# A change to a kernel

A Trainium2 kernel in raw Bass for eight cores. Each change is traced through the code before it is run; then its result is given, and at the end why.

## The inputs

From the reference program:

~~~python
D_MODEL = 1024
BATCH = 8
SEQ = 4096
DEPTH = 2
N_MIXERS = 2
D_FF = 2816
NORM_EPS = 1e-6
GLA_HEADS = 4
GLA_DK = D_MODEL // 2
GLA_DV = D_MODEL
GLA_HEAD_K = GLA_DK // GLA_HEADS
GLA_HEAD_V = GLA_DV // GLA_HEADS
GLA_GATE_RANK = 16
GLA_TAU = 16.0
GLA_CHUNK = 64
GLA_IN = 2 * GLA_DK + 2 * GLA_DV + GLA_GATE_RANK
DIFF_HEADS = 8
DIFF_HEAD_DIM = D_MODEL // (2 * DIFF_HEADS)
DIFF_V_DIM = 2 * DIFF_HEAD_DIM
DIFF_IN = 3 * D_MODEL
Q_BLOCK = 128
kernel_name = "hybrid_gla_diffattn_macaron"
def setup_inputs(seed: int = 0) -> dict:
    key = jax.random.key(seed)
    ks = iter(jax.random.split(key, 64))
    def w(shape, fan_in):
        return jax.random.normal(next(ks), shape, jnp.float32) * (fan_in ** -0.5)
    def gain(n):
        return 1.0 + 0.02 * jax.random.normal(next(ks), (n,), jnp.float32)
    def small(shape, s):
        return s * jax.random.normal(next(ks), shape, jnp.float32)
    inp = {"x": jax.random.normal(next(ks), (BATCH, SEQ, D_MODEL), jnp.float32)}
    inp["l0_norm_ffn1"] = gain(D_MODEL)
    inp["l0_ffn1_w_in"] = w((D_MODEL, 2 * D_FF), D_MODEL)
    inp["l0_ffn1_w_down"] = w((D_FF, D_MODEL), D_FF)
    inp["l0_norm_mix"] = gain(D_MODEL)
    inp["l0_gla_w_in"] = w((D_MODEL, GLA_IN), D_MODEL)
    inp["l0_gla_w_gate2"] = w((GLA_GATE_RANK, GLA_DK), GLA_GATE_RANK)
    inp["l0_gla_b_gate2"] = small((GLA_DK,), 0.1)
    inp["l0_gla_norm_out"] = gain(GLA_HEAD_V)
    inp["l0_gla_w_out"] = w((GLA_DV, D_MODEL), GLA_DV)
    inp["l0_norm_ffn2"] = gain(D_MODEL)
    inp["l0_ffn2_w_in"] = w((D_MODEL, 2 * D_FF), D_MODEL)
    inp["l0_ffn2_w_down"] = w((D_FF, D_MODEL), D_FF)
    inp["l1_norm_ffn1"] = gain(D_MODEL)
    inp["l1_ffn1_w_in"] = w((D_MODEL, 2 * D_FF), D_MODEL)
    inp["l1_ffn1_w_down"] = w((D_FF, D_MODEL), D_FF)
    inp["l1_norm_mix"] = gain(D_MODEL)
    inp["l1_diff_w_in"] = w((D_MODEL, DIFF_IN), D_MODEL)
    inp["l1_diff_lambda_q1"] = small((DIFF_HEAD_DIM,), 0.1)
    inp["l1_diff_lambda_k1"] = small((DIFF_HEAD_DIM,), 0.1)
    inp["l1_diff_lambda_q2"] = small((DIFF_HEAD_DIM,), 0.1)
    inp["l1_diff_lambda_k2"] = small((DIFF_HEAD_DIM,), 0.1)
    inp["l1_diff_norm_out"] = gain(DIFF_V_DIM)
    inp["l1_diff_w_out"] = w((D_MODEL, D_MODEL), D_MODEL)
    inp["l1_norm_ffn2"] = gain(D_MODEL)
    inp["l1_ffn2_w_in"] = w((D_MODEL, 2 * D_FF), D_MODEL)
    inp["l1_ffn2_w_down"] = w((D_FF, D_MODEL), D_FF)
    inp["final_norm"] = gain(D_MODEL)
    return inp
~~~

## The kernel

This version passes the check below. Parts that the changes do not touch are left out, as marked.

~~~python
import numpy as np
import ml_dtypes
from collections import Counter
from contextlib import ExitStack
import concourse.bass as bass
import concourse.mybir as mybir
from concourse.bass_utils import run_bass_kernel_spmd
F32 = mybir.dt.float32
BF16 = mybir.dt.bfloat16
ALU = mybir.AluOpType
AF = mybir.ActivationFunctionType
D = 1024
# ... lines 13 to 16 left out
TT = 512
NS = TT // 128
NT = SEQ // TT
# ... lines 20 to 48 left out
class Tl:
    def __init__(self, name, dsem=None):
        self.name = name
        self.w = None
        self.r = []
        self.dsem = dsem
        self.dead = False
        self.wt = 0.0
        self.rt = 0.0
        self.weng = None
        self.qr = []
        self.qw = []
        self.open = False
    def idle(self):
        return not (self.qr or self.qw or self.open)
class K:
    def __init__(self, nc, stack, dry):
# ... lines 66 to 76 left out
        self.ninst = 0
        self.dcnt = {}
        self.live = []
        self.dfree = 0.0
        self.rows = False
        self.train = []
    def new_sem(self, name):
        self.nsem += 1
        if self.dry:
            return None
        return self.stack.enter_context(self.nc.semaphore(f"s_{name}_{self.nsem}"))
    def dsem(self, name):
        key = ("dma", name, self.nsem)
        self.semof[key] = self.new_sem("d" + name)
        self.dcnt[key] = 0
        return key
    def tile(self, name, dma=False):
        t = Tl(name)
        if dma:
            t.dsem = self.dsem(name)
        return t
    def view(self, name, lo, hi, dsem=None):
        t = Tl(name, dsem)
        t.lo, t.hi = lo, hi
        pend = {}
        for o in list(self.live):
            if o.lo < hi and lo < o.hi:
                if not o.idle():
                    raise RuntimeError(f"view {name} over {o.name} in use")
                for d in ([o.w] if o.w else []) + o.r:
                    if pend.get(d[0], 0) < d[1]:
                        pend[d[0]] = d[1]
# ... lines 109 to 114 stand in the diff
    def area_idle(self, lo, hi):
        return all(o.idle() for o in self.live if o.lo < hi and lo < o.hi)
    def _deps(self, eng, reads, writes):
        deps = {}
        for t in list(reads) + list(writes):
            if t.dead:
                raise RuntimeError(f"use of retired view {t.name}")
        def add(d):
            if d is None:
                return
            key, c = d
            if deps.get(key, 0) < c:
                deps[key] = c
        for t in reads:
            add(t.w)
        for t in writes:
            add(t.w)
            for d in t.r:
                add(d)
        return deps
    def _wait(self, eng, deps):
        for key, c in deps.items():
            if eng.ordered and key[0] == eng.name:
                continue
            if eng.known.get(key, 0) >= c:
                continue
            if key[0] != "dma":
                src = self.engs[key[0]]
                if key == src.key and c > src.count:
                    raise RuntimeError(f"wait on unissued inc: {eng.name} waits {key} {c} > {src.count}")
            if not self.dry:
                eng.h.wait_ge(self.semof[key], c)
            self.nwaits += 1
            eng.known[key] = c
            if key[0] != "dma":
# ... lines 150 to 154 left out
    def op(self, eng, fn, reads=(), writes=(), inc=True, us=0.2, rows=False):
# ... lines 156 to 158 left out
        st = eng.t
        for t in reads:
            if t.wt > st:
                st = t.wt
        for t in writes:
            if t.rt > st:
                st = t.rt
            if t.wt > st and not (eng.ordered and t.weng is eng):
                st = t.wt
        eng.t = st + us
        eng.busy += us
        vis = eng.t + eng.lat
        for t in reads:
            if vis > t.rt:
                t.rt = vis
        for t in writes:
            t.wt = vis
# ... lines 176 to 193 left out
        if not self.dry:
            for t in reads:
                t.r.append(my)
# ... lines 197 to 199 left out
    def dma(self, q, dst, src, pairs, us, train=False):
        assert dst.dsem is not None
        srcs = [] if src is None else (list(src) if isinstance(src, (list, tuple)) else [src])
        st = max([q.t] + [s.wt for s in srcs] + [dst.wt, dst.rt])
        ahead = self.train[-IN_FLIGHT] if train and len(self.train) >= IN_FLIGHT else None
        if ahead is not None:
            st = max(st, ahead[0])
        q.t = st + (0.6 if q is self.pool else 0.35 if q is self.act else 0.1)
        self.dfree = max(self.dfree, q.t) + us
        land = self.dfree + (CAST_LAT if q is self.pool else DMA_LAT)
        for s in srcs:
            s.rt = max(s.rt, land)
        dst.wt = land
        dst.weng = None
        if train:
            self.train.append([land, None, q.t])
        if self.dry:
            return
        deps = self._deps(q, srcs, [dst])
        if ahead is not None and deps.get(ahead[1][0], 0) < ahead[1][1]:
            deps[ahead[1][0]] = ahead[1][1]
        self._wait(q, deps)
        sem = self.semof[dst.dsem]
        for o, i in pairs():
            q.h.dma_start(out=o, in_=i).then_inc(sem, 16)
            self.dcnt[dst.dsem] += 16
        my = (dst.dsem, self.dcnt[dst.dsem])
        for t in srcs:
            t.r.append(my)
        dst.w = my
        dst.r = []
        if train:
            self.train[-1][1] = my
# ... lines 233 to 236 left out
        self.eng, self.body, self.reads, self.writes = eng, body, reads, writes
        self.prio, self.seq, self.guard, self.bank = prio, seq, guard, bank
class Req:
    __slots__ = ("reads", "writes", "guard", "bank", "slots", "ctl", "alt")
    def __init__(self, reads=(), writes=(), guard=None, bank=False, slots=(), ctl=False, alt=None):
        self.reads, self.writes, self.guard = reads, writes, guard
        self.bank, self.slots, self.ctl, self.alt = bank, slots, ctl, alt
class Stream:
    def __init__(self, gen, prio, wait=0.0):
        self.gen, self.prio, self.wait = gen, prio, wait
# ... lines 247 to 256 left out
class Sched:
# ... lines 258 to 267 left out
    def post(self, eng, body, reads=(), writes=(), prio=5, guard=None, bank=False, lazy=None):
        self.seq += 1
        o = Op(eng, body, tuple(reads), tuple(writes), prio, self.seq, guard, bank, lazy)
        for t in o.reads:
            t.qr.append(o)
        for t in o.writes:
            t.qw.append(o)
        eng.ops.append(o)
        return o
    def hold(self, t):
        self.seq += 1
        o = Op(None, None, (), (t,), 0, self.seq, None, False, None)
        t.qw.append(o)
# ... lines 281 to 284 left out
    def op_ready(self, o):
# ... lines 286 to 295 left out
        for t in o.reads:
# ... lines 297 to 299 left out
            if t.wt > r:
                r = t.wt
        for t in o.writes:
# ... lines 303 to 308 left out
            if t.wt > r:
                r = t.wt
            if t.rt > r:
                r = t.rt
# ... lines 313 to 319 left out
    def req_ready(self, q):
# ... lines 321 to 329 left out
        for t in q.reads:
            if t.qw:
                return None
            if t.wt > r:
                r = t.wt
        for t in q.writes:
            if t.qw or t.qr or t.open:
                return None
            if t.rt > r:
                r = t.rt
            if t.wt > r and t.weng is not self.k.pe:
                r = t.wt
# ... lines 342 to 351 left out
    def best(self, e):
        cands = []
        for o in e.ops:
            r = self.op_ready(o)
            if r is not None:
                cands.append((r, o.prio, o.seq, o, None))
        if e is self.k.pe:
            for n, s in enumerate(self.streams):
# ... lines 360 to 362 left out
                if r is not None:
                    cands.append((r, s.prio, n, None, s))
                if s.req.alt is not None:
                    r = self.req_ready(s.req.alt)
                    if r is not None:
                        cands.append((r, LAST, n, None, s))
        if not cands:
            return None
        st = max(e.t, min(c[0] for c in cands))
        lim = st + 0.02
        cands = [c for c in cands if c[0] <= lim + (c[4].wait if c[4] and c[1] is not LAST else 0.0)]
        c = min(cands, key=lambda c: (c[1], c[0] + self.nudge(), c[2])) if len(cands) > 1 else cands[0]
        return max(st, c[0]), c
    def poll(self):
        again = True
        while again:
            again = False
            for s in list(self.streams):
# ... lines 381 to 386 left out
    def run(self):
        k = self.k
        while True:
# ... lines 390 to 397 left out
            _, e, (r, prio, n, o, s) = pick
# ... lines 399 to 419 left out
NKV = 6
# ... lines 421 to 431 left out
KVW = 512 + 4 * 130
# ... lines 433 to 438 left out
A_QT = 0
A_KV = A_QT + 8 * TT * 2
A_PT = A_KV + NKV * KVW * 2
# ... lines 442 to 452 left out
def ffn_slots(fi, part):
    b = fi * W_FFN
    return list(range(b, b + 22)) if part == "gu" else list(range(b + 22, b + 34))
def build_nc():
    wseq = program(None, None)[0]
    best = None
    for variant in range(24):
        nxt, t, _ = program(None, wseq, variant)
        if best is None or t < best[0]:
            best = (t, wseq, variant, nxt)
    _, _, variant, wseq = best
    for _ in range(2):
        nxt, t, _ = program(None, wseq, variant)
# ... lines 466 to 473 left out
def program(nc, wseq, variant=0):
# ... lines 475 to 477 left out
    PE, ACT, DVE, POOL, SP = k.pe, k.act, k.dve, k.pool, k.sp
    sc = Sched(k, variant)
    post = sc.post
# ... lines 481 to 487 left out
        def rearrange(self, p, **kw):
            return self
    fake = Fake()
    def din(name, shape, dt=F32):
        if dry:
            return fake
        return nc.dram_tensor(name, list(shape), dt, kind="ExternalInput").ap()
# ... lines 495 to 507 left out
    kvc = fake if dry else nc.dram_tensor("kvc", [8, NT, 128, KVW], BF16).ap()
    def sb(name, shape, dt):
        if dry:
            return fake
        return stack.enter_context(nc.sbuf_tensor("sb_" + name, list(shape), dt))
    ident = sb("ident", [128, 128], BF16); t_ident = k.tile("ident", dma=True)
    trib = sb("trib", [128, 128], BF16); t_trib = k.tile("trib", dma=True)
    mask = sb("mask", [128, 128], BF16); t_mask = k.tile("mask", dma=True)
    norms = sb("norms", [128, 7, KC], F32); t_norms = k.tile("norms", dma=True)
    wg2b = sb("wg2b", [17, GLA_DK], BF16); t_wg2b = k.tile("wg2b", dma=True)
    ggout = sb("ggout", [128, 256], F32); t_ggout = k.tile("ggout", dma=True)
    dgout = sb("dgout", [128, 128], F32); t_dgout = k.tile("dgout", dma=True)
    lams = sb("lams", [128, 8], F32); t_lams = k.tile("lams")
    gf = sb("gf", [128, D], F32); t_gf = k.tile("gf", dma=True)
    xt = sb("xt", [128, 2, NS, D], F32)
    t_xt = [[k.tile(f"xt{p}_{s}", dma=True) for s in range(NS)] for p in range(2)]
    hT = sb("hT", [128, 2, KC, TT], BF16)
    t_hT = [[k.tile(f"hT{p}_{s}") for s in range(NS)] for p in range(2)]
    wring = [sb(f"wring{i}", [128, SLOT], BF16) for i in range(NRING)]
    t_wring = [k.tile(f"wring{i}", dma=True) for i in range(NRING)]
# ... lines 528 to 532 left out
    xin = sb("xin", [128, D], F32); t_xin = k.tile("xin", dma=True)
# ... lines 534 to 538 left out
    t_ssq = [[k.tile(f"ssq{p}_{s}") for s in range(NS)] for p in range(2)]
    rstd = sb("rstd", [128, 2, NS], F32)
    t_rstd = [[k.tile(f"rstd{p}_{s}") for s in range(NS)] for p in range(2)]
# ... lines 542 to 545 left out
    t_dec = [[k.tile(f"dec{p}_{s}") for s in range(NS)] for p in range(2)]
    sml = [sb(f"sml{i}", [128, 32], F32) for i in range(2)]
    t_sml = [[k.tile(f"sml{i}_{j}") for j in range(3)] for i in range(2)]
# ... lines 549 to 553 left out
    def carve(p, lo, nbytes, dt, pattern=None, **kw):
        lo += p * WB
        ap = work[:, lo // 2:(lo + nbytes) // 2]
        if dt == F32:
            ap = ap.bitcast(F32)
        if pattern:
            ap = ap.rearrange(pattern, **kw)
        return ap
    def view(p, name, lo, hi, dsem=None):
        return k.view(name, p * WB + lo, p * WB + hi, dsem)
    def settled(p, lo, hi):
        return Req(guard=lambda: k.area_idle(p * WB + lo, p * WB + hi), ctl=True)
    psall = fake if dry else stack.enter_context(nc.psum_tensor("ps_all", [128, 8, 512], F32))
    bank = [psall[:, i, :] for i in range(8)]
    t_bank = [k.tile(f"bank{i}") for i in range(8)]
    def bank_bf(i):
        return bank[i].bitcast(BF16).rearrange("p (a b) -> p a b", a=KC)
    lock = {"own": None}
    ALL, LOW = tuple(range(8)), (0, 1)
    def pick_bank():
        bi, bt = None, 0.0
        for i in (ALL if lock["own"] is None else LOW):
# ... lines 576 to 578 left out
            v = t.rt if t.weng is PE else max(t.wt, t.rt)
# ... lines 580 to 582 left out
    def pick_group(most, until):
        c = []
        for i in (ALL if lock["own"] is None else LOW)[1:]:
            t = t_bank[i]
            if not (t.open or t.qr or t.qw):
                c.append((t.rt if t.weng is PE else max(t.wt, t.rt), i))
# ... lines 589 to 594 left out
        t_bank[b].open = True
    def closed(b):
        t_bank[b].open = False
    R_EPS_D, R_EPS_GLA, R_EPS_DIFF = D * EPS, 256 * EPS, 128 * EPS
    def load(dst, t, src, us, prio=5, q=None, after=()):
        post(q or SP, lambda: k.dma(q or SP, t, after, lambda: [(dst, src)], us), reads=after, writes=[t], prio=prio)
    def load_x(t, s, after=()):
        p = t % 2
        r0 = t * TT + s * 128
        post(SP, lambda: k.dma(SP, t_xt[p][s], after, lambda: [(xt[:, p, s, :], x_d[r0:r0 + 128, :])], 1.65),
# ... lines 605 to 617 left out
    def dve(fn, reads=(), writes=(), us=0.2, prio=5, guard=None):
        post(DVE, lambda: k.op(DVE, fn, reads, writes, us=us), reads, writes, prio, guard)
    def act_(fn, reads=(), writes=(), us=0.2, prio=5):
        post(ACT, lambda: k.op(ACT, fn, reads, writes, us=us), reads, writes, prio)
    def pool(fn, reads=(), writes=(), us=0.2, prio=5):
# ... lines 623 to 625 left out
    def scale_const(ap, t, v, us=0.3, prio=6):
# ... lines 627 to 660 left out
    def ring_load(key, i):
# ... lines 662 to 670 left out
        else:
# ... lines 672 to 686 left out
            ts = Tl(f"scr{sid}", wst_sem[i])
# ... lines 688 to 730 left out
        post(ACT, body, [t_xt[p][s]], [t_junk, t_ssq[p][s]], prio=4)
# ... lines 732 to 745 left out
        post(POOL, body, [t_ssq[p][s], t_cst], [t_ssq[p][s], t_rstd[p][s]], prio=1)
    def post_tr(src_fn, t_src, p, s, n_idx, hold):
        t_src = t_src if isinstance(t_src, list) else [t_src]
        def body(b):
            pt = bank_bf(b)
            for kc in range(KC):
                k.op(PE, lambda: nc.tensor.transpose(pt[:, kc, :], src_fn(kc), ident[:]),
                     reads=t_src + [t_ident], writes=[t_bank[b]], inc=(kc == KC - 1), us=MM128)
# ... lines 754 to 763 left out
        post(PE, body, t_src + [t_ident], (), prio=(0, 0), bank=True)
    def post_norm(p, s, n_idx, src=None):
        post_rstd(p, s)
        src, t_src = src or (xt[:, p, s, :], t_xt[p][s])
        hold = sc.hold(t_hT[p][s])
        def body():
            free = [i for i in range(NHB) if t_hb[i].idle()]
            i = min(free, key=lambda i: t_hb[i].rt)
            k.op(DVE, lambda: nc.vector.tensor_scalar(out=hb[i][:], in0=src,
                                                      scalar1=rstd[:, p, s:s + 1], scalar2=None, op0=ALU.mult),
                 reads=[t_rstd[p][s], t_src], writes=[t_hb[i]], us=0.76)
            post_tr(lambda kc: hb[i][:, kc * 128:(kc + 1) * 128], t_hb[i], p, s, n_idx, hold)
        post(DVE, body, [t_rstd[p][s], t_src], (), prio=3,
# ... lines 777 to 783 left out
    def early_norm(t, s):
        p = t % 2
        r0 = t * TT + s * 128
        post(SP, lambda: k.dma(SP, t_xin, None, lambda: [(xin[:], x_d[r0:r0 + 128, :])], 1.65),
             writes=[t_xin], prio=2)
        for of in range(2):
# ... lines 790 to 793 left out
            post(ACT, body, [t_xin], [t_junk, t_ssq[p][s]], prio=4)
        post_rstd(p, s)
        def body():
            free = [i for i in range(NHB) if t_hb[i].idle()]
            i = min(free, key=lambda i: t_hb[i].rt)
# ... lines 799 to 803 left out
        post(DVE, body, [t_rstd[p][s], t_xin], (), prio=3, guard=lambda: any(t.idle() for t in t_hb))
    def early_place(t):
        p = t % 2
        for s in range(NS):
# ... lines 808 to 810 left out
            post_tr(lambda kc, i=i: hb[i][:, kc * 128:(kc + 1) * 128], t_hb[i], p, s, 0, sc.hold(t_hT[p][s]))
        early[t] = True
    normed = Counter()
    out_sems = [[k.dsem(f"out{p}_{s}") for s in range(NS)] for p in range(2)]
    last_out = []
    def pipe_done(t, s, of, n_idx):
# ... lines 817 to 830 left out
        t_out = Tl(f"o{t}_{s}", out_sems[p][s])
        post(SP, lambda: k.dma(SP, t_out, t_xt[p][s], lambda: [(out_d[r0:r0 + 128, :], xt[:, p, s, :])], 1.65),
             reads=[t_xt[p][s]], writes=[t_out], prio=4)
        last_out.append(t_out)
        if t + 2 < NT:
            load_x(t + 2, s)
    def next_th():
        free = [i for i in range(NTH) if not t_th[i].open]
        return min(free, key=lambda i: (len(t_th[i].qr) + len(t_th[i].qw), t_th[i].rt))
    def ev_gate(b, lo=0, n=TT):
        q = next_th()
        tv = th[q][:, 0:n]
        act_(lambda: nc.scalar.activation(out=tv, in_=bank[b][:, lo:lo + n], func=AF.Tanh, scale=0.5),
             reads=[t_bank[b]], writes=[t_th[q], t_bank[b]], us=0.17 + n / 1200.0, prio=1)
        dve(lambda: nc.vector.scalar_tensor_tensor(out=tv, in0=tv, scalar=1.0, in1=bank[b][:, lo:lo + n],
# ... lines 846 to 849 left out
    def whole(t):
        return dict(lo=0, n=TT, area=t % 2, base=0, key=lambda sid: wkey(t, sid), ss=range(NS),
                    parts=((0, 256), (256, 128), (384, 128)))
    def half(t, g):
        tag = t + 200 if g == 0 else t
        return dict(lo=256 * g, n=256, area=(t + 1 - g) % 2, base=FFN_BYTES if g == 0 else 0,
                    key=lambda sid: (tag, sid), ss=(2 * g, 2 * g + 1),
                    parts=((256 * g, 128), (256 * g + 128, 128)))
    def ffn_gu(t, fi, f):
        p, lo0, n0, area, base = t % 2, f["lo"], f["n"], f["area"], f["base"]
        size = NHC * n0 * 2
        yield settled(area, base, base + size)
        act = f["act"] = carve(area, base, size, BF16, "p (c t) -> p c t", c=NHC)
        t_act = f["t_act"] = [view(area, f"act{c}", base + c * n0 * 2, base + (c + 1) * n0 * 2) for c in range(NHC)]
        slots = ffn_slots(fi, "gu")
        src = t_hT[p][lo0 // 128:(lo0 + n0) // 128]
        def mm(b, i, u, kc, lo, n):
            w = wring[i][:].rearrange("p (kc c) -> p kc c", kc=KC)
            k.op(PE, lambda: nc.tensor.matmul(bank[b][:, lo:lo + n], lhsT=w[:, kc, u * 128:(u + 1) * 128],
                                              rhs=hT[:, p, kc, lo:lo + n], start=(kc == 0), stop=(kc == KC - 1)),
                 reads=[t_wring[i]] + t_hT[p][lo // 128:(lo + n) // 128], writes=[t_bank[b]], inc=(kc == KC - 1),
# ... lines 871 to 885 left out
        bs = yield Req(reads=src[0:f["parts"][0][1] // 128], slots=(f["key"](slots[0]),), bank=4)
        for b in bs:
            opened(b)
        for lo, n in f["parts"]:
            for (c, u), b in zip(units, bs):
                key = f["key"](slots[c])
                yield Req(reads=t_hT[p][lo // 128:(lo + n) // 128], slots=(key,) if lo == lo0 else ())
                i = take(key)
                for kc in range(KC):
                    mm(b, i, u, kc, lo, n)
                if lo + n == lo0 + n0:
                    evict(c, u, b)
        for c, u in units[len(bs):]:
# ... lines 899 to 901 left out
            b = yield Req(reads=src, slots=(key,), bank=True)
            i = take(key)
            opened(b)
            for kc in range(4):
                mm(b, i, u, kc, lo0, n0)
            yield Req()
            for kc in range(4, 8):
                mm(b, i, u, kc, lo0, n0)
            evict(c, u, b)
    def ffn_down(t, fi, n_idx, f):
# ... lines 912 to 914 left out
        for of in range(2):
            for s in f["ss"]:
                b = None
                c0 = s * 128 - f["lo"]
# ... lines 919 to 944 left out
    def feat_unit(t, key, cc, b, kcs=range(KC)):
        p = t % 2
        i = take(key)
        w = wring[i][:].rearrange("p (kc c) -> p kc c", kc=KC)
        for kc in kcs:
            k.op(PE, lambda: nc.tensor.matmul(bank[b][:], lhsT=w[:, kc, cc * 128:(cc + 1) * 128],
                                              rhs=hT[:, p, kc, :], start=(kc == 0), stop=(kc == KC - 1)),
                 reads=[t_wring[i]] + t_hT[p], writes=[t_bank[b]], inc=(kc == KC - 1), us=MM512)
# ... lines 953 to 965 left out
    def tok_proj(t, sids, consumer, passes=None, ok=None):
        p = t % 2
        for hf, ss, tag in passes or [(hf, range(NS), None) for hf in range(2)]:
            keys = [wkey(t, sids[2 * hf + j]) if tag is None else (tag, sids[2 * hf + j]) for j in range(2)]
            for s in ss:
# ... lines 971 to 973 left out
                for kc in range(KC):
                    if kc == 4:
                        yield Req(slots=(keys[1],))
                    if kc % 4 == 0:
                        i = take(keys[kc // 4])
                    k.op(PE, lambda: nc.tensor.matmul(bank[b][:], lhsT=hT[:, p, kc, s * 128:(s + 1) * 128],
                                                      rhs=wring[i][:, (kc % 4) * 512:(kc % 4 + 1) * 512],
                                                      start=(kc == 0), stop=(kc == KC - 1)),
                         reads=[t_wring[i], t_hT[p][s]], writes=[t_bank[b]], inc=(kc == KC - 1), us=MM512)
                consumer(hf, s, b)
# ... lines 984 to 986 left out
    def out_proj(t, sids, n_idx, ok, gs=None):
        p = t % 2
        def cons(hf, s, b):
            dve(lambda: nc.vector.tensor_tensor(out=xt[:, p, s, hf * 512:(hf + 1) * 512], in0=bank[b][:],
                                                in1=xt[:, p, s, hf * 512:(hf + 1) * 512], op=ALU.add),
                reads=[t_bank[b], t_xt[p][s]], writes=[t_xt[p][s], t_bank[b]], us=0.69, prio=0)
            pipe_done(t, s, hf, n_idx)
        passes = None
        if gs:
            passes = [(hf, (2 * g, 2 * g + 1), t + 100 * g) for g in gs for hf in range(2)]
        yield from tok_proj(t, sids, cons, passes, ok)
    gst = {}
    def gate_pre(t):
# ... lines 1000 to 1002 left out
        sph = [carve(p, P + i * 1024, 1024, BF16) for i in range(NS)]
        t_sph = [view(p, f"sph{i}", P + i * 1024, P + (i + 1) * 1024) for i in range(NS)]
        spl = [carve(p, P + 4096 + i * 1024, 1024, BF16) for i in range(NS)]
        t_spl = [view(p, f"spl{i}", P + 4096 + i * 1024, P + 4096 + (i + 1) * 1024) for i in range(NS)]
        spf, t_spf = carve(p, P + 8192, 2048, F32), view(p, "spf", P + 8192, P + 10240)
        glr, t_glr = carve(p, P + 10240, 1024, BF16), view(p, "glr", P + 10240, P + 11264)
        g = gst[t] = dict(sph=sph, t_sph=t_sph, spl=spl, t_spl=t_spl, a=0, b=0, v=0, r=0, o=0, fin=0, tr=0)
        dve(lambda: nc.vector.memset(glr[0:17, :], 1.0), writes=[t_glr], us=0.55)
        key = wkey(t, W_GLA)
        for s in range(NS):
# ... lines 1013 to 1016 left out
            w = wring[i][:, 0:KC * GLA_R].rearrange("p (kc c) -> p kc c", kc=KC)
            for kc in range(KC):
                k.op(PE, lambda: nc.tensor.matmul(bank[b][0:16, 0:128], lhsT=w[:, kc, :], rhs=hT[:, p, kc, sl],
                                                  start=(kc == 0), stop=(kc == KC - 1)),
                     reads=[t_wring[i], t_hT[p][s]], writes=[t_bank[b]], inc=(kc == KC - 1), us=MM128)
# ... lines 1022 to 1029 left out
            def chain(s=s, b=b):
                act_(lambda: nc.scalar.activation(out=spf[:], in_=bank[b][:], func=AF.Exp, scale=-1.0),
                     reads=[t_bank[b]], writes=[t_spf, t_bank[b]], us=0.6, prio=1)
                act_(lambda: nc.scalar.activation(out=spf[:], in_=spf[:], func=AF.Ln, bias=cst[:, 5:6]),
# ... lines 1034 to 1040 left out
    def gate_sum(t, Eb, t_Eb, Ei, t_Ei):
        p = t % 2
        g = gst[t]
        for s in range(NS):
# ... lines 1045 to 1056 left out
            def exps(s=s, bT=bT, b=b):
                act_(lambda: nc.scalar.activation(out=Eb[:, :, s * 128:(s + 1) * 128], in_=bT, func=AF.Exp),
                     reads=[t_bank[b]], writes=t_Eb + [t_bank[b]], us=0.6, prio=1)
                act_(lambda: nc.scalar.activation(out=Ei[:, :, s * 128:(s + 1) * 128], in_=bT, func=AF.Exp,
# ... lines 1061 to 1066 left out
    def gla_proj(t):
# ... lines 1068 to 1070 left out
        Eb = carve(p, G_E, 8192, F32, "p (h t) -> p h t", h=4)
        t_Eb = [view(p, f"Eb{h}", G_E + h * 2048, G_E + (h + 1) * 2048) for h in range(4)]
        Ei = carve(p, G_E + 8192, 8192, F32, "p (h t) -> p h t", h=4)
        t_Ei = [view(p, f"Ei{h}", G_E + 8192 + h * 2048, G_E + 8192 + (h + 1) * 2048) for h in range(4)]
        sc.streams.append(Stream(gate_sum(t, Eb, t_Eb, Ei, t_Ei), (1, 2 + t)))
# ... lines 1076 to 1094 left out
        qd = carve(p, G_Q, 4096, BF16, "p (h t) -> p h t", h=4)
        t_qd = [view(p, f"qd{h}", G_Q + h * 1024, G_Q + (h + 1) * 1024) for h in range(4)]
        ki = carve(p, G_K, 4096, BF16, "p (h t) -> p h t", h=4)
# ... lines 1098 to 1103 left out
        g.update(qd=qd, t_qd=t_qd, ki=ki, t_ki=t_ki)
        sc.streams.append(Stream(gla_core(t), (1, 2 + t)))
        sc.streams.append(Stream(gla_fin(t), (1, 2 + t)))
        yield settled(p, G_E, G_E + 16384)
        vv = carve(p, G_E, 8192, BF16, "p (s c) -> p s c", s=NS)
        t_vv = [[view(p, f"vv{s}_{h}", G_E + s * 2048 + h * 1024, G_E + s * 2048 + (h + 1) * 1024) for h in range(2)]
                for s in range(NS)]
        sr = carve(p, G_E + 8192, 8192, BF16, "p (s c) -> p s c", s=NS)
        t_sr = [[view(p, f"sr{s}_{h}", G_E + 8192 + s * 2048 + h * 1024, G_E + 8192 + s * 2048 + (h + 1) * 1024)
                 for h in range(2)] for s in range(NS)]
        g.update(vv=vv, t_vv=t_vv, sr=sr, t_sr=t_sr)
        def v_cons(hf, s, b):
            g["v"] += 1
            dve(lambda: nc.vector.tensor_copy(out=vv[:, s, hf * 512:(hf + 1) * 512], in_=bank[b][:]),
                reads=[t_bank[b]], writes=[t_vv[s][hf], t_bank[b]], us=0.69, prio=0)
        def r_cons(hf, s, b):
            g["r"] += 1
            q = ev_gate(b)
            dve(lambda: nc.vector.tensor_tensor(
                out=sr[:, s, hf * 512:(hf + 1) * 512].rearrange("p (h c) -> p h c", h=2),
                in0=th[q][:].rearrange("p (h c) -> p h c", h=2),
                in1=ggout[:].unsqueeze(1).to_broadcast([128, 2, 256]), op=ALU.mult),
                reads=[t_th[q], t_ggout], writes=[t_sr[s][hf]], us=0.69, prio=3)
        yield from tok_proj(t, [W_GLA + 5 + j for j in range(4)], v_cons)
        yield from tok_proj(t, [W_GLA + 9 + j for j in range(4)], r_cons)
    def gla_core(t):
# ... lines 1130 to 1134 left out
        kt = [carve(p, C + i * 1024, 1024, BF16) for i in range(2)]
        t_kt = [view(p, f"kt{i}", C + i * 1024, C + (i + 1) * 1024) for i in range(2)]
        attm = [carve(p, C + 2048 + i * 1024, 1024, BF16, "p (h t) -> p h t", h=4) for i in range(2)]
        t_attm = [view(p, f"attm{i}", C + 2048 + i * 1024, C + 2048 + (i + 1) * 1024) for i in range(2)]
        g["osb"] = osb = [carve(p, C + 4096 + i * 2048, 2048, F32, "p (h v) -> p h v", h=2) for i in range(3)]
        g["t_osb"] = t_osb = [view(p, f"gosb{i}", C + 4096 + i * 2048, C + 4096 + (i + 1) * 2048) for i in range(3)]
        def S1(s):
# ... lines 1142 to 1158 left out
            act_(lambda: nc.scalar.copy(out=kt[am][:].rearrange("p (h d) -> p h d", h=4), in_=pt[:, 0:4, :]),
                 reads=[t_bank[b2]], writes=[t_kt[am], t_bank[b2]], us=0.59, prio=1)
        def S2(s):
            sl = slice(s * 128, (s + 1) * 128)
            am = s % 2
            for j in range(2):
# ... lines 1165 to 1178 left out
                def cp(o=osb[n % 3], to=t_osb[n % 3], b=b, ob=ob):
                    if lock["own"] is None:
                        act_(lambda: nc.scalar.copy(out=o[:], in_=ob), reads=[t_bank[b]], writes=[to, t_bank[b]],
# ... lines 1182 to 1211 left out
    def gla_fin(t):
        p = t % 2
        g = gst[t]
        for n in range(2 * NS):
# ... lines 1216 to 1218 left out
            def norm(s=s, j=j, osb=osb, to=to, m=gsm[n % 2], tm=t_gsm[n % 2]):
                for h in range(2):
                    def sq(h=h):
                        act_(lambda: nc.scalar.activation(out=junk[:, 0:256], in_=osb[:, h, :],
# ... lines 1223 to 1225 left out
                post(POOL, lambda: rstd_ops(m[:, 4:6], m[:, 0:2], R_EPS_GLA, 2, tm, tm, 0.71),
                     [tm, t_cst], [tm], prio=1)
                for h in range(2):
                    def fin(h=h):
                        o = sr[:, s, j * 512 + h * 256:j * 512 + (h + 1) * 256]
                        dve(lambda: nc.vector.scalar_tensor_tensor(out=o, in0=osb[:, h, :], scalar=m[:, 4 + h:5 + h],
                                                                   in1=o, op0=ALU.mult, op1=ALU.mult),
                            reads=[to, tm, t_sr[s][j]], writes=[t_sr[s][j]], us=0.45, prio=1)
                    fin()
            norm()
            g["fin"] += 1
            if j == 1:
                def tr(s=s):
                    hold = sc.hold(t_hT[p][s])
                    post_tr(lambda kc: sr[:, s, kc * 128:(kc + 1) * 128], t_sr[s], p, s, None, hold)
                tr()
                g["tr"] += 1
    kst_sem = [[k.dsem(f"kst{p}_{i}") for i in range(8)] for p in range(2)]
    vst_sem = [[[k.dsem(f"vst{p}_{i}_{h}") for h in range(4)] for i in range(2)] for p in range(2)]
    kv_sem = [[k.dsem(f"kv{p}_{i}") for i in range(NKV)] for p in range(2)]
    t_kc, t_vc = {}, {}
    ast = {}
    def diff_proj(t):
        p = t % 2
        yield settled(p, 0, ATT_BYTES)
        qT = carve(p, A_QT, 8 * TT * 2, BF16, "p (h t) -> p h t", h=8)
        t_qT = [view(p, f"qT{h}", A_QT + h * TT * 2, A_QT + (h + 1) * TT * 2) for h in range(8)]
        VB = 4 * 4 * 130 * 2
        vst = [carve(p, A_PT + i * VB, VB, BF16, "p (h s c) -> p h s c", h=4, s=4) for i in range(2)]
        vst_flat = [carve(p, A_PT + i * VB, VB, BF16, "p (h c) -> p h c", h=4) for i in range(2)]
        t_vst = [view(p, f"vst{i}", A_PT + i * VB, A_PT + (i + 1) * VB) for i in range(2)]
        kv = [carve(p, A_KV + i * KVW * 2, KVW * 2, BF16) for i in range(NKV)]
        t_kv = [view(p, f"kv{i}", A_KV + i * KVW * 2, A_KV + (i + 1) * KVW * 2, dsem=kv_sem[p][i])
# ... lines 1259 to 1265 stand in the diff
                if (h, b) not in t_kc or (h, b) not in t_vc:
                    break
                n = st["ld"] % NKV
                st["ld"] += 1
                def go(n=n, h=h, b=b):
                    k.dma(SP, t_kv[n], [t_kc[h, b], t_vc[h, b]], lambda: [(kv[n][:, :], kvc[h, b, :, :])], 1.1)
                post(SP, go, [t_kc[h, b], t_vc[h, b]], [t_kv[n]], prio=2)
        kv_issue()
        ast[t] = dict(qT=qT, t_qT=t_qT, kv=kv, t_kv=t_kv, its=its, st=st, kv_issue=kv_issue)
        for i in range(2):
# ... lines 1276 to 1287 stand in the diff
                        post(ACT, lambda: k.dma(ACT, tv, t_vst[hf],
                                               lambda: [(kvc[h, t, :, 512:KVW], vst_flat[hf][:, hh, :])], 0.7),
                             [t_vst[hf]], [tv], prio=2)
                    st_()
        def q_cons(c, b):
            st["q"] += 1
# ... lines 1294 to 1299 stand in the diff
            post(ACT, lambda: k.dma(ACT, tk, t_qT[c], lambda: [(kvc[c, t, :, 0:512], qT[:, c, :])], 0.7),
                 [t_qT[c]], [tk], prio=2)
            kv_issue()
        yield from tok_proj(t, [W_DIFF + 8 + j for j in range(4)], v_cons)
        yield from feat_proj(t, [W_DIFF + 4 + j for j in range(4)], k_cons)
        ast[t]["kids"] = Stream(attention(t), (1, 2))
        sc.streams.append(ast[t]["kids"])
        yield from feat_proj(t, [W_DIFF + j for j in range(4)], q_cons)
    def att_its(t):
        its = []
        for g in range(2):
            for h in range(8):
                u = []
                for b in range(t + 1):
                    if b < t:
                        prs = [(0, False), (2, False)]
                    else:
                        prs = [(0, True)] if g == 0 else [(0, False), (2, True)]
                    for n, (kb, dg) in enumerate(prs):
                        u.append(dict(g=g, h=h, b=b, kb=kb, diag=dg, kvf=(n == 0), kvl=(n == len(prs) - 1),
                                      first=False, last=False))
                u[0]["first"] = True
                u[-1]["last"] = True
                its += u
        return its
    def attention(t):
        p = t % 2
        a = ast[t]
        qT, t_qT, kv, t_kv, its, st = a["qT"], a["t_qT"], a["kv"], a["t_kv"], a["its"], a["st"]
        yield settled(p, A_PT, ATT_BYTES)
        yield Req(guard=lambda: lock["own"] is None and st["ld"] > 0 and st["q"] > 0, ctl=True)
        me = ("att", t)
        lock["own"] = me
        pT = [carve(p, A_PT + i * 2048, 2048, BF16, "p (m q) -> p m q", m=2) for i in range(3)]
        t_pT = [view(p, f"pT{i}", A_PT + i * 2048, A_PT + (i + 1) * 2048) for i in range(3)]
        osb = [carve(p, A_OSB + i * 2080, 2080, F32, "p (j m c) -> p j m c", j=2, m=2) for i in range(2)]
        t_osb = [view(p, f"osb{i}", A_OSB + i * 2080, A_OSB + (i + 1) * 2080) for i in range(2)]
        og = carve(p, A_OG, 4096, BF16, "p (j c) -> p j c", j=2)
# ... lines 1338 to 1342 left out
        def exps(n):
# ... lines 1344 to 1346 left out
            act_(lambda: nc.scalar.activation(out=pT[pi][:, :, 0:ncol], in_=psall[:, b0:b0 + 2, 0:ncol],
# ... lines 1348 to 1357 left out
            st["nqk"] = n + 1
        def qk(n):
# ... lines 1360 to 1364 left out
            for kk in range(2):
                for m in range(2):
# ... lines 1367 to 1369 left out
                    k.op(PE, lambda: nc.tensor.matmul(psall[:, b0 + m, kk * 256:kk * 256 + w], lhsT=lhs,
                                                      rhs=qT[m * 64:(m + 1) * 64, h, qs:qs + w],
                                                      start=True, stop=True),
                         reads=[t_kv[ki], t_qT[h]], writes=[t_bank[b0 + m]], inc=(kk == 1),
                         us=0.5 * w / 256 * MM256, rows=True)
        def qk_gen():
            n = 0
            for it in its:
                if it["kvf"]:
                    st["cur"] += 1
                it["kn"], it["ki"] = st["cur"], st["cur"] % NKV
            def ask(n, m, alt=None):
                its_ = its[n:n + m]
                b = 2 + 2 * (n % 2)
                return Req(reads=[t_kv[it["ki"]] for it in its_] + [t_qT[it["h"]] for it in its_],
                           writes=t_bank[b:b + 2] if len(its_) == 1 else t_bank[2:6],
                           guard=lambda: (st["npv"] >= n - 2 and its_[-1]["kn"] < st["ld"]
                                          and st["q"] > its_[-1]["h"]), alt=alt)
            while n < N:
# ... lines 1389 to 1393 left out
                if w == 2:
                    if st["npv"] >= n - 1:
                        exps(n + 1)
                    else:
                        late_exp.append(n + 1)
                n += w
        def pv_gen():
            un = -1
            for n in range(N):
                it = its[n]
                pi = n % 3
                if st["nqk"] <= n:
                    yield Req(guard=lambda: st["nqk"] > n, ctl=True)
                ki = it["ki"]
                yield Req(reads=[t_pT[pi], t_kv[ki]], writes=[t_bank[6], t_bank[7]])
                for kk in range(2):
                    for j in range(2):
# ... lines 1411 to 1417 left out
                        for m in range(2):
                            v = kv[ki][:, 512 + (it["kb"] + kk) * 130:512 + (it["kb"] + kk) * 130 + 129]
                            k.op(PE, lambda: nc.tensor.matmul(obv[j][:, m, 0:129], lhsT=pT[pi][:, m, c0:c0 + 128],
                                                              rhs=v, start=(it["first"] and kk == 0 and m == 0),
                                                              stop=(lastj and m == 1), skip_group_check=True),
                                 reads=[t_pT[pi], t_kv[ki]], writes=[t_bank[6 + j]], inc=(m == 1), us=MM128)
                st["npv"] = n + 1
                if late_exp and n + 1 >= late_exp[0] - 2:
                    exps(late_exp.pop())
                if it["kvl"]:
                    st["rel"] += 1
# ... lines 1429 to 1432 left out
            lock["own"] = None
        soon = (0, 0) if t < 3 else (4, 3)
        def fin(un):
# ... lines 1436 to 1449 left out
            post(DVE, small, [to, t_lams], [ts[0], ts[1]], prio=soon[1])
# ... lines 1451 to 1460 left out
            for j in range(2):
                def sq(j=j):
                    act_(lambda: nc.scalar.activation(out=junk[:, 0:128], in_=o[:, j, 0, 0:128], func=AF.Square,
# ... lines 1464 to 1466 left out
            post(POOL, lambda: rstd_ops(sm[:, 12:14], sm[:, 8:10], R_EPS_DIFF, 2, ts[2], ts[2], 0.71),
# ... lines 1468 to 1475 left out
            if h == 7:
                g = un // 8
                for j in range(2):
                    def tr(j=j):
                        hold = sc.hold(t_hT[p][2 * g + j])
                        post_tr(lambda kc: og[:, j, kc * 128:(kc + 1) * 128], t_og[j], p, 2 * g + j, None, hold)
                        st["tr"] += 1
                    tr()
# ... lines 1484 to 1488 left out
    def mark(t, name):
        marks.append((t, name, k.pe.t))
# ... lines 1491 to 1497 left out
    def tile_gen(t):
# ... lines 1499 to 1503 left out
        sc.streams.append(Stream(gate_pre(t), (1, 2 + t)))
# ... lines 1505 to 1508 left out
        yield from out_proj(t, [W_GLA + 13 + j for j in range(4)], 2, lambda s: gst[t]["tr"] > s)
# ... lines 1510 to 1518 left out
        if t == NT - 1:
            sc.streams.append(Stream(tail_gen(t, 0), (2, t + 2)))
# ... lines 1521 to 1525 left out
        yield from out_proj(t, [W_DIFF + 12 + j for j in range(4)], 5, lambda s: ast[t]["st"]["tr"] > s,
# ... lines 1527 to 1531 left out
        if t + 2 < NT:
            for s in range(2, NS):
                early_norm(t + 2, s)
            sc.streams.append(Stream(early_place(t + 2), (1, 2)))
# ... lines 1536 to 1539 left out
    def tail_gen(t, g):
        f = half(t, g)
        yield from out_proj(t, [W_DIFF + 12 + j for j in range(4)], 5, lambda s: ast[t]["st"]["tr"] > s, (g,))
# ... lines 1543 to 1546 left out
    def start(t):
        s = Stream(tile_gen(t), (2, t))
        main[t] = s
        sc.streams.append(s)
# ... lines 1551 to 1574 left out
def pack_weights(f):
# ... lines 1576 to 1589 left out
        for of in range(2):
            for j in range(6):
                rows(i * W_FFN + 22 + of * 6 + j, wd[j * 512:min(DFF, (j + 1) * 512), of * 512:(of + 1) * 512])
    def halves(sid, a):
        for hf in range(2):
            for j in range(2):
                rows(sid + 2 * hf + j, a[j * 512:(j + 1) * 512, hf * 512:(hf + 1) * 512])
# ... lines 1597 to 1609 left out
def make_in_maps(inputs, n_cores=8):
# ... lines 1611 to 1624 left out
    for ci in range(n_cores):
        m = dict(shared)
        m["x"] = np.ascontiguousarray(x[ci])
        maps.append(m)
    return maps
def kernel(**inputs):
    nc = build_nc()
    in_maps = make_in_maps(inputs, 8)
    res = run_bass_kernel_spmd(nc, in_maps, core_ids=list(range(8)))
    return np.stack([np.asarray(r["out"], dtype=np.float32) for r in res.results], axis=0)
~~~

## The check

Each version is built for the chip and then run in the instruction-level simulator with its race detector on. The run must end, and the outputs must be finite and agree with the reference within bounds. A version can fail by a data race, a semaphore race, a deadlock, NaN or inf, wrong values, a read of memory that it has not written, or a refusal by the build. The simulator fills memory that was never written with NaN and refuses most reads of bytes that still belong to an earlier tile. The race detector takes semaphore waits and drains, with what follows from them, as order. Queue order serves between TensorE's matmuls and transposes, except in the row-tile case below; on another engine it does not order a compute instruction's write after an earlier compute instruction's read, whatever the distance. It also counts as data races, when nothing orders them, two engines on one PSUM bank and 32-partition quadrant, reads included; two matmuls from different row tiles of one tiling mode into one bank and quadrant; and two Pool instructions in which different Q7 cores both read or both write the same 16 partitions, the cores being counted from each operand's start partition. A wait on an engine's compute instruction covers its earlier compute instructions. Most reads of SBUF or PSUM bytes last written under another tensor's name are refused, padding included.

## Change 1, to the kernel above

~~~diff
--- before.py
+++ after.py
@@ -109,6 +109,12 @@
                 t.rt = max(t.rt, o.wt, o.rt)
                 self.live.remove(o)
                 o.dead = True
+                for a, b in ((o.lo, lo), (hi, o.hi)):
+                    if a < b:
+                        rest = Tl(o.name)
+                        rest.lo, rest.hi, rest.w, rest.r = a, b, o.w, list(o.r)
+                        rest.wt, rest.rt = o.wt, o.rt
+                        self.live.append(rest)
         t.r = list(pend.items())
         self.live.append(t)
         return t
@@ -1259,7 +1265,9 @@
                 for i in range(NKV)]
         its = att_its(t)
         blks = [(it["h"], it["b"]) for it in its if it["kvf"]]
-        st = {"ld": 0, "rel": 0, "nqk": 0, "npv": 0, "cur": -1, "q": 0, "tr": 0}
+        own = NKV if t == 0 else 0
+        kvall = carve(p, A_KV, NKV * KVW * 2, BF16, "p (n w) -> p n w", n=NKV)
+        st = {"ld": own, "rel": 0, "nqk": 0, "npv": 0, "cur": -1, "q": 0, "tr": 0}
         def kv_issue():
             while st["ld"] < len(blks) and st["ld"] < st["rel"] + NKV:
                 h, b = blks[st["ld"]]
@@ -1276,12 +1284,21 @@
             def ones(i=i):
                 dve(lambda: nc.vector.memset(vst[i][:, :, :, 128:130], 1.0), writes=[t_vst[i]], us=0.2)
             ones()
+        if own:
+            dve(lambda: nc.vector.memset(kvall[:, :, 512:KVW].rearrange("p n (s c) -> p n s c", s=4)[:, :, :, 128:130],
+                                         1.0), writes=t_kv, us=0.2)
         def v_cons(hf, s, b):
-            act_(lambda: nc.scalar.copy(out=vst[hf][:, :, s, 0:128],
-                                        in_=bank[b].rearrange("p (h c) -> p h c", h=4)),
-                 reads=[t_bank[b]], writes=[t_vst[hf], t_bank[b]], us=0.59, prio=1)
+            n = min(4, max(0, own - 4 * hf))
+            src = bank[b].rearrange("p (h c) -> p h c", h=4)
+            if n:
+                act_(lambda: nc.scalar.copy(out=kvall[:, 4 * hf:4 * hf + n, 512 + s * 130:512 + s * 130 + 128],
+                                            in_=src[:, 0:n, :]),
+                     reads=[t_bank[b]], writes=t_kv[4 * hf:4 * hf + n] + [t_bank[b]], us=0.17 + n * 0.105, prio=1)
+            if n < 4:
+                act_(lambda: nc.scalar.copy(out=vst[hf][:, n:4, s, 0:128], in_=src[:, n:4, :]),
+                     reads=[t_bank[b]], writes=[t_vst[hf], t_bank[b]], us=0.17 + (4 - n) * 0.105, prio=1)
             if s == NS - 1:
-                for hh in range(4):
+                for hh in range(n, 4):
                     def st_(hh=hh):
                         h = hf * 4 + hh
                         tv = t_vc[h, t] = Tl(f"vc{h}_{t}", vst_sem[p][hf][hh])
@@ -1294,6 +1311,13 @@
             dve(lambda: nc.vector.tensor_copy(out=qT[:, c, :], in_=bank[b][:]),
                 reads=[t_bank[b]], writes=[t_qT[c], t_bank[b]], us=0.69, prio=0)
         def k_cons(c, b):
+            if c < own:
+                act_(lambda: nc.scalar.copy(out=kvall[:, c, 0:512], in_=bank[b][:]),
+                     reads=[t_bank[b]], writes=[t_kv[c], t_bank[b]], us=0.59, prio=1)
+                tk = t_kc[c, t] = t_vc[c, t] = Tl(f"kc{c}_{t}", kst_sem[p][c])
+                post(ACT, lambda: k.dma(ACT, tk, t_kv[c], lambda: [(kvc[c, t, :, :], kvall[:, c, :])], 1.1),
+                     [t_kv[c]], [tk], prio=2)
+                return
             act_(lambda: nc.scalar.copy(out=qT[:, c, :], in_=bank[b][:]),
                  reads=[t_bank[b]], writes=[t_qT[c], t_bank[b]], us=0.59, prio=1)
             tk = t_kc[c, t] = Tl(f"kc{c}_{t}", kst_sem[p][c])
~~~

### Trace

1. The diff, hunk by hunk.
- Hunk 1, `K.view`: parts of a retired view outside `[lo, hi)` stay in `self.live` as `rest` tiles with `w`, `r`, `wt`, `rt` copied.
- Hunk 2, `diff_proj`: `own = NKV` for `t == 0`, else 0; new AP `kvall` [128, 6, 1032] BF16 over `A_KV`; `st["ld"]` starts at `own`.
- Hunk 3: a DVE memset of the ones columns of `kvall` (writes all `t_kv`); `v_cons` splits its ACT copy between `kvall` and `vst`; the V store loop runs `range(n, 4)`.
- Hunk 4, `k_cons`: for `c < own`, an ACT copy into `kvall[:, c, 0:512]`, then one ACT-queue DMA of the slot to `kvc[c, t]` on `kst_sem[p][c]`; `t_kc` and `t_vc` share the tile; early `return` skips `kv_issue()`.

2. Hunk 1. For `o = [0, 8192)` and a new view `[0, 1024)`: the pair `(0, 0)` is skipped, `(1024, 8192)` becomes `rest`. The loop runs over `list(self.live)`, a copy, so `rest` is not revisited. `rest` has empty `qr`, `qw`, `open = False`, so it is idle and cannot raise "in use" or block `area_idle`. Later views collect more `pend` entries, all counts of operations already issued, since `o.idle()` was required. Extra waits on issued counts cannot form a cycle. The tail `half` views were a place where dependencies could drop; this adds them.

3. Shapes. `KVW = 512 + 520 = 1032`; a slot is 2064 bytes; `kv[i]` starts at `A_KV + i * 2064`, and `kvall[:, i, :]` is the same range. Six slots are 12384 bytes, from 8192 to `A_PT` = 20576. All are carved from `work`, so no tensor name changes and no space grows.

4. Memset. `kvall[:, :, 512:1032]` is [128, 6, 520], rearranged to [128, 6, 4, 130], sliced to [128, 6, 4, 2]: steps 1032, 130, 1. Three free dims, the same rank as `vst[i][:, :, :, 128:130]`; the Trainium skill page "SBUF — State Buffer" describes an operand with a 4-D layout and 16-bit steps, which 1032 fits. First offset 640 elements, aligned. As a write of `t_kv` it waits on each view's inherited `r`. Its DVE neighbours are the `vst` memsets, on disjoint bytes.

5. `v_cons`, `t = 0`. `hf = 0`: `n = min(4, 6) = 4`, slots 0..3, columns `512 + s*130 .. +128` (512..639 for `s = 0`, 902..1029 for `s = 3`); source [128, 4, 128]; no `vst` copy; `range(4, 4)` stores nothing. `hf = 1`: `n = 2`, slots 4, 5 get `src[:, 0:2, :]` (heads 4, 5), `vst[1][:, 2:4, s, 0:128]` gets heads 6, 7, stored to `kvc[6]`, `kvc[7]` at `s = 3`. The layout matches `vst_flat` ("h s c", 520 per head) and the PV read `512 + (kb + kk) * 130`. For `t > 0`, `n = 0`, and the single copy equals the old one.

6. Two ACT copies read one bank for `hf = 1`. Can the bank be reissued between them? Both are posted at once and both list `t_bank[b]` in reads and writes; `pick_group` skips a bank with `qr` or `qw`. The second copy waits on `t.w` of the first through `_deps`, and the next PE writer waits on the last. Posts that read and write one bank twice on ACT are also the form of `exps` in `gate_sum`; the ordering tests of `op_ready` are in lines left out. Both readers are one engine, so no collision arises.

7. Coverage of a slot before the first read. K columns 0..511 come from `k_cons`, V columns from four `v_cons` calls, columns 640, 641, 770, 771, 900, 901, 1030, 1031 from the memset: 512 + 512 + 8 = 1032. `tok_proj(... v_cons)` finishes before `feat_proj(... k_cons)`, so all V posts precede the K post. The store posts `[t_kv[c]]` as a read after them, and `k.dma` waits on `t.w`, the K copy, which itself waited on the earlier writers through `add(t.w)`. The full-slot store therefore reads written bytes only.

8. Block list for `t = 0`. `its` has 16 entries, each `g`, `h` one block: `g = 0` has one pair, `g = 1` has two with `kvf` on the first. `blks` = (0,0)..(7,0),(0,0)..(7,0); block n uses slot `n % 6`. Blocks 0..5 are heads 0..5 in slots 0..5, matching `kvall[:, c]`. First `kv_issue()`: `6 < 16` but `6 < 0 + 6` is false, so nothing loads. The calls after `c = 6, 7` also load nothing. Skipping `kv_issue()` for `c < 6` loses nothing, since the bound is already reached.

9. Continuation. After block 0's PV, `rel = 1`; block 6 = (6,0) loads into slot 0; `t_kc[6,0]` and `t_vc[6,0]` exist from the old path. The call to `kv_issue` after `st["rel"] += 1` lies in lines left out; the passing version needs 16 blocks through 6 slots with the same state `ld = 6, rel = 0` after its last `k_cons`, so attention begins in the identical state. Block 8 = (0,0) loads slot 2 from `kvc[0,0]`; block 15 = (7,0) goes to slot 3.

10. Does the reload of slot 0 overwrite it while the new store still reads it? The store does `t.r.append(my)` on `t_kv[0]` with `my = (kst_sem[0][0], 16)`. PE reads append further entries. The SP load's `_deps` adds every `d in t.r` of the destination, so SP waits `kst_sem >= 16` before the load. At schedule time the store sits in `t.qr` until run, posted before the load. That wait closes it.

11. DRAM and semaphores. `kvc[c, 0]` is written once, by one DMA of 128 rows of 2064 bytes, BF16 to BF16 from ACT, no cast. Loads list `[t_kc, t_vc]`, the same tile twice; `_deps` takes the maximum per key, and `post` appends the op twice to `tk.qr`. `post_rstd` lists tiles in both lists but not twice in one; removal from `qr` is in lines left out, as is the readiness test, so a duplicate entry is unverified. A per-element removal loop mirroring `post` balances it. `kst_sem[0][c]` goes to 16 at `t = 0` and 32 at `t = 2`; the second store follows tile 0's attention, whose loads of blocks 8..13 waited on 16, and tile 2's `qT` copy comes through the view chain on the same area. `vst_sem[0][0][*]` is first used at `t = 2`, count 16 from `dcnt`.

12. Removed work. For `c < 6` K no longer passes through `qT[:, c, :]`; `q_cons` is now the first writer and waits on the view's inherited `r`. `vst[0]` at `t = 0` is only memset; the later `pT` views inherit its `w`. The attention guard `st["ld"] > 0` holds at once, but the stream starts after all `k_cons` posts, and `ask` reads `t_kv[...]`, blocked by `if t.qw: return None`. QK and PV list `t_kv[ki]` as reads and wait on the ACT K copy.

13. Weighing. No printed line shows a fault. The riskiest new access is the SP reload of slots 0..5 against the ACT-queue store, closed by `for d in t.r: add(d)`. The residual doubt is the duplicated tile in the load's read list and the schedule shift from hunk 1. The forecast is a pass.

Verdict before the run: it passes the check (chance of passing: 80 in 100).

### Result

The version passed the check. It also gave the right result on a Trainium2 chip.

## Why change 1 passed

A near version failed with a data race:

~~~text
RaceCondition: Single-core race (core 0)
WRITE(sb_work) without proper synchronization with prior op READ(sb_work) that updates s_dvst0_1_2_98 to 16, but this WRITE only waited on s_dvst0_1_2_98 >= 0. The prior op is SDMA packets on HWDGE queue of Activation (qActDynamicHW) engines 0,1,2,3,4,5,6,7,8,9,10,11,12,13,14,15 (#0 on engine 0).
Prior Instruction I-8391 : ACT DMACopy out=[dt.bfloat16@kvc_set+6341120:[[1032, 128], [1, 520]]] in=[dt.bfloat16@sb_work_set+13408:[[34976, 128], [1, 520]]] queue=qActDynamicHW mode=Copy oob_is_err=True cce_op=AluOpType.bypass single_packet=False ant_dge_precooked=True  update:S[s_dvst0_1_2_98]+=16
[cut]
~~~

From that version to this one:

~~~diff
--- before.py
+++ after.py
@@ -110,4 +110,10 @@
                 self.live.remove(o)
                 o.dead = True
+                for a, b in ((o.lo, lo), (hi, o.hi)):
+                    if a < b:
+                        rest = Tl(o.name)
+                        rest.lo, rest.hi, rest.w, rest.r = a, b, o.w, list(o.r)
+                        rest.wt, rest.rt = o.wt, o.rt
+                        self.live.append(rest)
         t.r = list(pend.items())
         self.live.append(t)
~~~

The weak place is reuse of the `vst` staging area. The message's read starts at element 13408 of `sb_work`, byte 26816: `A_PT` 20576 + `VB` 4160 + 2 × 1040, which is `vst_flat[1][:, 2, :]`. The destination 6341120 = 6 × 8 × 128 × 1032 + 512 is `kvc[6, 0]`, head 6's V store, I-8391.

In `attention`, `pT2` spans 24672..26720 and overlaps `vst1` (24736..28896). Without the hunk, `self.live.remove(o)` retires all of `vst1`, and only `pT2` inherits its reads. A later view over 26720..28896 finds nothing live, so its writer waits only on `s_dvst0_1_2_98 >= 0`. That writer is likely the first write to `osb`; the message is cut and `A_OSB` is not printed. `settled` tests only that the store was issued.

The rule comes from the code: a view waits only on what `self.live` still holds for its range. The line `rest.lo, rest.hi, rest.w, rest.r = a, b, o.w, list(o.r)`, with `self.live.append(rest)`, keeps 26720..28896 live with the store's count of 16, and `_deps` makes the writer wait for it.

The original kernel has the same gap. It was likely covered by a wait reached earlier in its schedule.

The trace in hindsight. The pass followed from hunk 1, which step 2 cleared as harmless and credited only at the tail `half` views. The trace never found that it is needed: `pT2` retires `vst1` while the stores of heads 6 and 7 may still be reading it. Step 2's pointer to "the tail `half` views" was a guess, and step 13 ranked the slot reload as riskiest. Steps 7 and 10 close real risks correctly.

Step 8 is false in "`its` has 16 entries": it has 8 + 16 = 24; `blks` has 16.

Steps 6, 9 and 11 rested on left-out lines. The build and run settle the doubt about a tile listed twice in the load's reads.

To carry over. When a change shifts the schedule around an area that is re-carved into views of other sizes, list the byte ranges of old and new views. Check that every new view over an old DMA source inherits that DMA's completion wait, not only the first view that overlaps it.
